# A change to a kernel

A Trainium2 kernel in raw Bass. Each change is traced through the code before it is run; then its result is given, and at the end why.

## The inputs

From the reference program:

~~~python
D_MODEL = 1024
BATCH = 1
SEQ = 256
DEPTH = 1
HEAD_DIM = 64
SB_HEADS = (D_MODEL // 2) // HEAD_DIM
DIFF_HEADS = (D_MODEL // 2) // (2 * HEAD_DIM)
SB_WIDTH = SB_HEADS * HEAD_DIM
DIFF_WIDTH = DIFF_HEADS * 2 * HEAD_DIM
MIX_WIDTH = SB_WIDTH + DIFF_WIDTH
IN_WIDTH = 3 * MIX_WIDTH
D_FF = -(-8 * D_MODEL // (3 * 256)) * 256
Q_BLOCK = 128
ROPE_THETA = 10000.0
NORM_EPS = 1e-6
SUBLN_EPS = 1e-5
DEPTH_2 = 2
N_Q_HEADS = 8
N_KV_HEADS = 2
Q_PER_KV = N_Q_HEADS // N_KV_HEADS
WINDOW = 128
ATTN_BLOCK = 128
ATTN_Q_WIDTH = N_Q_HEADS * HEAD_DIM
ATTN_KV_WIDTH = N_KV_HEADS * HEAD_DIM
N_RET_HEADS = 8
RET_KEY_DIM = 32
RET_VAL_DIM = 64
RET_CHUNK = 128
RET_QK_WIDTH = N_RET_HEADS * RET_KEY_DIM
RET_V_WIDTH = N_RET_HEADS * RET_VAL_DIM
D_FF_DENSE = 2816
N_EXPERTS = 8
TOP_K = 2
D_FF_EXPERT = 1408
N_DENSE_LAYERS = (DEPTH_2 + 1) // 2
N_MOE_LAYERS = DEPTH_2 // 2
IN_WIDTH_2 = sum(IN_SIZES)
DEEPNORM_ALPHA = (2 * DEPTH_2) ** 0.25
DEEPNORM_BETA = (8 * DEPTH_2) ** -0.25
def setup_inputs(seed=0):
    out = dict(first_inputs(seed))
    for name, value in second_inputs(seed + 1).items():
        if name != "x":
            out[name + "_2"] = value
    return out
def setup_inputs(seed=0):
    import zlib
    import numpy as np
    out = dict(_drawn_inputs(seed))
    spreads = {}
    factors = {'diff_q_norm_g': 4.317,
     'diff_k_norm_g': 5.42,
     'lambda_q1': 55.884,
     'lambda_k2': 2.822,
     'diff_subln_g': 4.792,
     'ffn_norm_g': 4.291,
     'ln_emb_g_2': 2.692,
     'ln_emb_b_2': 2.697,
     'b_gate_2': 52.355,
     'sink_logits_2': 61.75,
     'decay_fwd_2': 21.896,
     'decay_bwd_2': 22.016,
     'w_o_attn_2': 2.729,
     'router_b_2': 52.558}
    for name, (base, spread) in spreads.items():
        noise = np.random.default_rng([zlib.crc32(name.encode()), seed]).standard_normal(out[name].shape)
        drawn = base * np.exp(spread * noise) if base else spread * noise
        out[name] = jnp.asarray(drawn.astype(out[name].dtype))
    for name, factor in factors.items():
        out[name] = (out[name] * factor).astype(out[name].dtype)
    return out
~~~

## The kernel

This version passes the check below. Parts that the changes do not touch are left out, as marked.

~~~python
import math
from contextlib import ExitStack
import numpy as np
import concourse.bass as bass
from concourse import mybir
F32 = mybir.dt.float32
F32R = mybir.dt.float32r
U32 = mybir.dt.uint32
ALU = mybir.AluOpType
ACT = mybir.ActivationFunctionType
AX = mybir.AxisListType
P = 128
T = 256
TT = T // P
D = 1024
KT = D // P
# ... lines 17 to 27 left out
RING = 3
UNIT = 2048
BIG = 1.0e30
SCALE = 64 ** -0.5
# ... lines 32 to 37 left out
U_MIX = [U_FFN1 + 33, U_FFN1 + 33 + 27 + 33]
U_FFN2 = U_MIX[0] + 27
U_MOE = U_MIX[1] + 27
CHUNKS = [(0, 512), (512, 512), (1024, 384)]
DOWN_TILES = [(0, 4), (4, 4), (8, 3)]
EXPERT_UNITS = [(kind, c, half) for c in range(3) for kind in "GU" for half in range(2)] + \
    [("D", c, part) for part in range(3) for c in range(2)]
PER_EXPERT = len(EXPERT_UNITS)
RAW_MOE = 2 * RING
W_MOE = RING + 1
# ... lines 48 to 53 left out
Q_MIX = [Q_FFN1 + 22, Q_FFN1 + 22 + 27 + 22]
# ... lines 55 to 59 left out
HAS = {kind: [n for n, (k, _) in enumerate(IN1) if k == kind] for kind, _ in IN1}
ORDER1 = [("unit", 0), ("unit", 1), ("sb_z", 0), ("unit", 2), ("unit", 3), ("unit", 4), ("sb_cum", 0),
          ("unit", 5), ("unit", 6), ("sb_pv", 0), ("sb_z", 1), ("unit", 7), ("unit", 8),
          ("sb_cum", 1), ("rot", 0), ("unit", 9), ("sb_pv", 1), ("rot", 1), ("unit", 10), ("unit", 11), ("d_t", 0), ("d_s", 0),
          ("d_s", 1), ("wo_half", 0), ("d_p", 0), ("d_x", 0), ("d_p", 1), ("d_pv", 0), ("d_x", 1), ("d_pv", 1),
# ... lines 65 to 79 stand in the diff
PAIRS = [0, 7, 9, 11, 13, 15, 17]
CONSTS = {}
def constants():
# ... lines 83 to 104 left out
    at = 0
# ... lines 106 to 110 left out
def two_blocks(nc, A, const_dram, out):
    with ExitStack() as ctx:
        def sb(name, shape, dt=F32):
            return ctx.enter_context(nc.sbuf_tensor(name, shape, dt))
# ... lines 115 to 117 left out
        w_hi = sb("w_hi", [P, RING, UNIT], F32R)
        w_lo = sb("w_lo", [P, RING, UNIT], F32R)
        xt_hi = sb("xt_hi", [P, KT, T], F32R)
        xt_lo = sb("xt_lo", [P, KT, T], F32R)
        mt_hi = sb("mt_hi", [P, KT, T], F32R)
        mt_lo = sb("mt_lo", [P, KT, T], F32R)
# ... lines 124 to 132 left out
        ps = ctx.enter_context(nc.psum_tensor("ps", [P, 8, 512], F32))
        def table(name):
            at, n = CONSTS[name]
            return const[:, at:at + n]
        ident, later, ones, past, causal = (table(n) for n in ("ident", "later", "ones", "past", "causal"))
# ... lines 138 to 145 left out
        def tiny(at, n):
            return small[:, at:at + n]
# ... lines 148 to 157 left out
        def over(name, parent_at, at, n, dt=F32R):
# ... lines 159 to 192 left out
        gates = area(5888, TT, 2048)
        decay = area(9984, 8, 2, T)
# ... lines 195 to 200 left out
        y_mix = area(9984, 2, TT, D)
        merged = area(0, TT, D)
# ... lines 203 to 206 left out
        ss = tiny(32, 32)
        rs = tiny(64, 32)
        lam4 = tiny(96, 256).rearrange("p (v e) -> p v e", v=4)
        lam2 = tiny(352, 2)
        lam = tiny(354, 1)
        mx, nm, sums, rec = tiny(356, 8), tiny(364, 8), tiny(372, 8), tiny(380, 8)
# ... lines 213 to 220 stand in the diff
        logit = tiny(112, 16).rearrange("p (t n) -> p t n", t=TT)
        tw = tiny(128, 8).rearrange("p (t n) -> p t n", t=TT)
        idx_f = tiny(136, 16).rearrange("p (t n) -> p t n", t=TT)
        gate8 = tiny(152, 32).rearrange("p (a t n) -> p a t n", a=2, t=TT)
        sel8 = tiny(192, 32).rearrange("p (a t n) -> p a t n", a=2, t=TT)
        rank8 = tiny(224, 16).rearrange("p (t n) -> p t n", t=TT)
# ... lines 227 to 237 left out
        hi_ready, lo_ready, unit_used = sem("hi_ready"), sem("lo_ready"), sem("unit_used")
        evacuated = [sem("evacuated0"), sem("evacuated1")]
# ... lines 240 to 248 left out
        consts_landed, small1_landed = sem("consts_landed"), sem("small1_landed")
# ... lines 250 to 254 left out
        S = {}
        def ev(name):
            if name not in S:
                S[name] = sem(name)
            return S[name]
        block = ctx.enter_context(nc.Block())
        class Chain:
            def __init__(self, engine, step):
                self.engine, self.step, self.n = engine, step, 0
            def __call__(self, ins):
                self.n += 1
                ins.then_inc(self.step, 1)
                self.engine.wait_ge(self.step, self.n)
        def wait_evacuated(eng, q):
            eng.wait_ge(evacuated[q % 2], q // 2 + 1)
        def rows_place(e):
            return (2, 1) if e == EXPERTS + 2 else (e % 2, (e + 1) // 2)
        def k_major(w):
            return w.rearrange("(k p) n -> p k n", p=P)
        @block.sync
        def _(sp):
            sp.dma_start(x[:, 0, :], A["x"][0, 0:P, :]).then_inc(x_landed[0], 16)
            sp.dma_start(ident, const_dram[:, 0:P]).then_inc(ev("ident_landed"), 16)
            sp.dma_start(x[:, 1, :], A["x"][0, P:T, :]).then_inc(x_landed[1], 16)
# ... lines 279 to 283 left out
            def load(u, slot, first, second, width=1024):
                if not (isinstance(u, int) and u < RING):
                    sp.wait_ge(lo_ready, u - RING + 1)
# ... lines 287 to 327 left out
            def load_moe(m, e):
# ... lines 329 to 335 left out
                if kind == "D":
                    at, n = DOWN_TILES[part]
                    v = A["moe_w2_2"][0, e].rearrange("e (k p) n -> p (e k) n", p=P)[:, at:at + n, c * 512:(c + 1) * 512]
                else:
                    at, n = CHUNKS[c]
                    w = A["moe_w1_2" if kind == "G" else "moe_w3_2"]
                    v = w[0, e].rearrange("e (k p) n -> p (e k) n", p=P)[:, 4 * part:4 * part + 4, at:at + n]
                rows, width = v.shape[1], v.shape[2]
# ... lines 344 to 349 left out
            def load_spill(k):
# ... lines 351 to 353 left out
                ahead = 0 if k else W_MOE
# ... lines 355 to 370 left out
        def _(pool):
            def row(v, n):
                return v.rearrange("(a n) -> a n", a=1).partition_broadcast(P) if len(v.shape) == 1 else v.partition_broadcast(P)
# ... lines 374 to 377 left out
            def load_norm(n):
                if n:
                    pool.wait_ge(gb_used, n)
                for i, v in enumerate(norms[n]):
                    if v is not None:
                        pool.dma_start(gb[:, i, :], row(v, D)).then_inc(gb_landed, 16)
# ... lines 384 to 387 left out
            pool.wait_ge(unit_used, 2)
            for i, name in enumerate(("lambda_q1", "lambda_k1", "lambda_q2", "lambda_k2")):
                pool.dma_start(lam4[:, i, :], row(A[name][0], 64)).then_inc(small1_landed, 16)
# ... lines 391 to 403 stand in the diff
                    pool.dma_start(rb, row(A["router_b_2"][0], 8)).then_inc(ev("router_landed"), 16)
                for n in range(4):
                    if n:
                        wait_evacuated(pool, Q_MIX[l] + 2 * n + 9)
                        wait_evacuated(pool, Q_MIX[l] + 2 * n + 10)
                    pool.dma_start(b_row, row(A["b_gate_2"][l, n * 512:(n + 1) * 512], 512)).then_inc(ev("b_row"), 16)
# ... lines 410 to 418 left out
            TTo, TS, CP = nc.gpsimd.tensor_tensor, nc.gpsimd.tensor_scalar, nc.gpsimd.tensor_copy
# ... lines 420 to 456 left out
            for e in range(1, EXPERTS + SPILLS):
# ... lines 458 to 464 left out
                place, _ = rows_place(e)
# ... lines 466 to 468 left out
        def _(act):
# ... lines 470 to 536 left out
            def sb_z(g):
                act.wait_ge(ev("sb_z"), g + 1)
# ... lines 539 to 546 stand in the diff
            def sb_pv(g):
                act.wait_ge(ev("sb_pv"), g + 1)
                A_(mt_hi[:, 2 * g:2 * g + 2, :], ps[:, 6 + g, :].rearrange("p (k t) -> p k t", k=2), ACT.Copy).then_inc(ev("sb_mt_hi"), 1)
# ... lines 550 to 556 left out
            def d_t(_):
                for i in range(2):
                    act.wait_ge(ev("d_turned"), i + 1)
                    A_(dqkT[i], ps[:, 2 + 2 * i:4 + 2 * i, :].rearrange("p b (k t) -> p (b k) t", k=2), ACT.Copy).then_inc(ev("d_copied"), 1)
# ... lines 561 to 575 left out
            def wo(n):
# ... lines 577 to 582 left out
            tasks = {"unit": unit1, "sb_z": sb_z, "sb_cum": sb_cum, "sb_pv": sb_pv, "rot": rot, "d_t": d_t, "d_s": d_s,
# ... lines 584 to 617 left out
            def mixer(l):
                U, Q = U_MIX[l], Q_MIX[l]
# ... lines 620 to 631 left out
                def unit(n):
# ... lines 633 to 641 left out
                    else:
                        act.wait_ge(unit_used, U + n + 1)
                    done = evacuated[(Q + n) % 2]
                    if n in (2, 3):
                        A_(qaT[:, 2 * n - 4:2 * n - 2, :], two, ACT.Copy).then_inc(done, 1)
                    elif n == 4:
# ... lines 648 to 650 left out
                        A_(va, src[:, T:2 * T].rearrange("p (t c) -> p t c", t=2), ACT.Copy).then_inc(done, 1)
                    elif n == 5:
                        A_(qrT, two, ACT.Copy).then_inc(done, 1)
                    elif n == 6:
                        A_(krT, two, ACT.Copy, scale=32 ** -0.5).then_inc(done, 1)
                    if n != 8:
                        split_next(U + n)
                def sigmoid(c):
                    for n in (13, 14):
# ... lines 660 to 677 stand in the diff
                    for c in range(8):
                        A_(g_s[:, c // 2, c % 2, :], g_s[:, c // 2, c % 2, :], ACT.Exp, bias=nm[:, c:c + 1],
                           scale=SCALE, accum_out=sums[:, c:c + 1])
                    A_(rec, rec, ACT.Exp).then_inc(ev("g_exp"), 1)
                def gqa_t(g):
                    act.wait_ge(ev("g_turned"), 2 * l + g + 1)
                    A_(g_t, ps[:, 2:6, :].rearrange("p h (k t) -> p h k t", k=2), ACT.Copy).then_inc(ev("g_probsT"), 1)
                def gqa_out(_):
                    for b in range(2):
                        act.wait_ge(ev("attn_turned"), 2 * l + b + 1)
                        A_(mt_hi[:, 2 * b:2 * b + 2, :], ps[:, 2 + b, :].rearrange("p (k t) -> p k t", k=2), ACT.Copy).then_inc(ev("attn_hi"), 1)
                def ret_mean(b):
                    act.wait_ge(ev("ret_centred"), 2 * l + b + 1)
                    A_(y_sq[b], y_n[b], ACT.Square).then_inc(ev("ret_squared"), 1)
# ... lines 692 to 704 stand in the diff
                    split_to(U + 27, w_hi[:, (U + 27) % RING, :], U + 24)
                    take_turned(n, 0, 0)
                    split_to(U + 28, w_hi[:, (U + 28) % RING, :], U + 25)
                    take_turned(n, 0, 1)
                    split_to(U + 29, w_hi[:, (U + 29) % RING, :], U + 26)
                    take_root(n, 1)
                    for half in range(2):
# ... lines 712 to 724 stand in the diff
            norm(4, fetch=False)
            act.wait_ge(ev("router_landed"), 32)
            A_(rw[:, :, 0:8], rw_raw[:, :].rearrange("p (k n) -> p k n", n=8), ACT.Copy).then_inc(ev("router_hi"), 1)
            mixer(1)
            fetch_table(ACT.Exp)
            act.wait_ge(ev("top_diff"), 1)
            A_(tw[:, :, 0:1], tw[:, :, 0:1], ACT.Exp).then_inc(ev("top_exp"), 1)
            def split_moe(m):
                if m >= PER_EXPERT * PASSES:
                    return
                k, s, width = m % RAW_MOE, m % W_MOE, unit_width(m)
                before = (U_MOE + k) // RING if k < RING else 0
                act.wait_ge(raw_moe_landed[k], 32 * (before + m // RAW_MOE + 1))
                act.wait_ge(unit_used, U_MOE + m - W_MOE + 1 if m >= W_MOE else U_MIX[1] + 23)
                A_(wh_moe[s][:, 0:width], raw_moe[k][:, 0:width], ACT.Copy).then_inc(hi_ready, 1)
            def take_rows(e, half, bank):
                act.wait_ge(x_turned, 2 * e + half + 1)
                A_(xg_hi[e % 2][:, half * 512:half * 512 + 512], ps[:, bank, :], ACT.Copy).then_inc(xg_hi_ready, 1)
# ... lines 743 to 809 left out
        def _(dve):
            link = Chain(dve, dve_step)
            TTo, TS, STT, CP = nc.vector.tensor_tensor, nc.vector.tensor_scalar, nc.vector.scalar_tensor_tensor, nc.vector.tensor_copy
# ... lines 813 to 821 left out
            def low_of(dst_lo, dst_hi, bank, wait_for, count, done):
                dve.wait_ge(wait_for, count)
                TTo(dst_lo, ps[:, bank, :].rearrange("p (k t) -> p k t", k=2), dst_hi.bitcast(F32), ALU.subtract).then_inc(done, 1)
# ... lines 825 to 889 left out
            def first_norm():
# ... lines 891 to 908 left out
                TTo(w_lo[:, 0, 0:1024], raw[:, 0, 0:1024], w_hi[:, 0, 0:1024].bitcast(F32), ALU.subtract).then_inc(ev("first_lo"), 1)
# ... lines 910 to 915 left out
                TTo(w_lo[:, 0, 1024:2048], raw[:, 0, 1024:2048], w_hi[:, 0, 1024:2048].bitcast(F32), ALU.subtract).then_inc(lo_ready, 1)
            first_norm()
            for u in range(1, RING):
                split_lo(u, u)
# ... lines 920 to 926 stand in the diff
                    by_t = [table(n).rearrange("p (t e) -> p t e", t=TT) for n in ("cos", "sin")]
                    g = gq[:, i, :].unsqueeze(1).to_broadcast([P, TT, 64])
# ... lines 929 to 932 left out
                link(TTo(lam, lam2[:, 0:1], lam2[:, 1:2], ALU.subtract))
                link(TS(lam, lam, -1.0, -LAMBDA_INIT, ALU.mult, ALU.add))
                link(TS(gsub, gsub, 1.0 - LAMBDA_INIT, None, ALU.mult))
            def blocks(v):
                return v.rearrange("p h (b n) -> p h b n", n=P)[:, :, 0:3:2, :]
            mask4 = past.unsqueeze(1).unsqueeze(1).to_broadcast([P, 4, 2, P])
# ... lines 939 to 945 stand in the diff
                link(TS(s_a, ps[:, 2:6, 0:384], SCALE, 0.0, ALU.mult, ALU.min))
                link(TTo(s_a, s_a, s_c, ALU.subtract))
# ... lines 948 to 1013 left out
            def add_unit(u, q, n, alpha):
                dve.wait_ge(unit_used, u + 1)
                v = x[:, :, n * 256:(n + 1) * 256]
                STT(v, v, alpha, ps[:, q % 2, :].rearrange("p (t c) -> p t c", t=2), ALU.mult, ALU.add).then_inc(evacuated[q % 2], 1)
# ... lines 1018 to 1024 left out
            tasks = {"unit": unit1, "sb_z": sb_z, "sb_cum": sb_cum, "sb_pv": sb_pv, "rot": rot, "d_t": lambda n: None,
                     "d_s": d_s, "d_p": d_p, "d_x": lambda n: None, "d_pv": d_pv, "d_rows": d_rows, "d_norm": d_norm,
                     "wo_half": lambda n: None,
                     "wo": lambda n: add_unit(U_WO + n, 12 + n, n, 1.0)}
            for name, n in ORDER1:
                if (name, n) == ("sb_z", 0):
# ... lines 1031 to 1036 stand in the diff
                for j in range(2):
                    bank = (s0[1] + j) % 2
# ... lines 1039 to 1042 left out
                    TTo(h_lo_t[:, j, :], hid[:, j, :], h_hi_t[:, j, :].bitcast(F32), ALU.subtract).then_inc(evacuated[bank], 1)
                    split_lo(u + j + RING, (s0[0] + j) % RING)
                split_lo(u + 2 + RING, (s0[0] + 2) % RING)
            def add_acc(n, alpha):
                def part(t, c):
                    if (t, c) == (1, 1):
                        dve.wait_ge(unit_used, U_MIX[n])
# ... lines 1050 to 1071 left out
            def mixer(l):
                U, Q = U_MIX[l], Q_MIX[l]
                def unit(n):
                    if n in (12, 14, 16, 18):
                        c = (n - 12) // 2
                        dve.wait_ge(ev("b_row"), 16 * (4 * l + c + 1))
                        for t in range(TT):
                            if t:
                                dve.wait_ge(unit_used, U + n + 1)
                            else:
                                dve.wait_ge(ev("first_rows"), 7 * l + PAIRS.index(n - 1) + 1)
# ... lines 1083 to 1099 stand in the diff
                    two = decay[:, 2 * n:2 * n + 2]
                    link(TTo(two, two, on.unsqueeze(1).to_broadcast([P, 2, 2, T]), ALU.mult))
                def gqa_s(g):
# ... lines 1103 to 1107 left out
                        last = STT(g_s[:, h, :, :], dist, -SLOPES[4 * g + h] / SCALE,
                                   ps[:, 2 + h, :].rearrange("p (t k) -> p t k", t=TT), ALU.mult, ALU.add)
# ... lines 1110 to 1116 stand in the diff
                    TS(nm, mx, -1.0, None, ALU.mult)
                    TTo(rec.rearrange("p (h t) -> p h t", t=TT), sk, mh, ALU.subtract).then_inc(ev("g_max"), 1)
                    dve.wait_ge(ev("g_exp"), 2 * l + g + 1)
                    link(TTo(rec, rec, sums, ALU.add))
                    link(nc.vector.reciprocal(rec_all[:, 8 * g:8 * g + 8], rec))
# ... lines 1122 to 1142 left out
                def ret_mean(b):
# ... lines 1144 to 1148 left out
                    TTo(y_n[b], src, mean.unsqueeze(3).to_broadcast([P, 2 * TT, 4, 64]), ALU.subtract).then_inc(ev("ret_centred"), 1)
                def ret_var(b):
                    dve.wait_ge(ev("ret_squared"), 2 * l + b + 1)
                    link(nc.vector.tensor_reduce(ss[:, 0:16].rearrange("p (w h) -> p w h", h=4), y_sq[b], AX.X, ALU.add))
                    TS(ss[:, 0:16], ss[:, 0:16], 1.0 / 64, LN_EPS, ALU.mult, ALU.add).then_inc(ev("group_var"), 1)
                def ret_norm(b):
                    take_group_rstd(3 + 2 * l + b, 16)
                    g = sg[:, :, :, b * 256:b * 256 + 256].rearrange("p d t (h e) -> p (d t) h e", e=64)
                    r4 = rs[:, 0:16].rearrange("p (w h) -> p w h", h=4).unsqueeze(3).to_broadcast([P, 2 * TT, 4, 64])
                    link(TTo(y_n[b], y_n[b], r4, ALU.mult))
                    link(TTo(g, g, y_n[b], ALU.mult))
                    c = slice(b * 256, b * 256 + 256)
# ... lines 1161 to 1184 stand in the diff
                        dve.wait_ge(unit_used, U + 26 + c)
                    else:
                        dve.wait_ge(ev("out_done"), 2 * l + c + 1)
                    v = x[:, t, c * 512:(c + 1) * 512]
                    STT(v, v, ALPHA, ps[:, q % 2, :], ALU.mult, ALU.add).then_inc(evacuated[q % 2], 1)
                    wait_evacuated(dve, q)
                def out(_):
# ... lines 1192 to 1203 stand in the diff
            ffn(U_FFN2, Q_FFN2, H_FFN2)
            norm(4, ready=add_acc(1, ALPHA), after=[U_MIX[1] + 2])
            dve.wait_ge(ev("router_hi"), 1)
            TTo(rw[:, :, 8:16], rw_raw[:, :].rearrange("p (k n) -> p k n", n=8), rw[:, :, 0:8].bitcast(F32), ALU.subtract).then_inc(ev("router_split"), 1)
            norm(5, ready=mixer(1), early=[U_MOE])
            dve.wait_ge(xt_ready, 4 * 6)
            CP(ss[:, 0:1], ms[:, 1:2]).then_inc(ev("routing"), 1)
# ... lines 1211 to 1256 left out
            def split_moe(m):
                if m >= PER_EXPERT * PASSES:
                    return
                s, width = m % W_MOE, unit_width(m)
# ... lines 1261 to 1364 left out
        def _(pe):
            MM, TR = nc.tensor.matmul, nc.tensor.transpose
            def product(dst, a_hi, a_lo, b_hi, b_lo, start, stop):
                MM(dst, a_hi, b_hi, start=start, stop=False)
                MM(dst, a_hi, b_lo, start=False, stop=False)
                return MM(dst, a_lo, b_hi, start=False, stop=stop)
# ... lines 1371 to 1379 left out
            def tokens_still(s, t, dst, xh=xt_hi, xl=xt_lo, k0=0, nk=KT, step=256, col=0, width=256, start=True, stop=True):
                for k in range(nk):
                    w = slice(k * step + col, k * step + col + width)
                    tok = slice(t * P, (t + 1) * P)
                    last = product(dst, xh[:, k0 + k, tok], xl[:, k0 + k, tok], w_hi[:, s, w], w_lo[:, s, w], start and k == 0, stop and k == nk - 1)
                return last
            def keep_busy(bank, n):
                for _ in range(n):
                    MM(ps[:, bank, 0:P], ident, ident, start=True, stop=True)
# ... lines 1389 to 1392 left out
            def turn_half(n, rows, t, half):
                pe.wait_ge(rows_ready, 4 * n + 2 * t + half + 1)
                for k in range(4):
                    at = (4 * half + k) * P
# ... lines 1397 to 1514 left out
            def wo(n):
# ... lines 1516 to 1520 left out
                for t in range(TT):
                    for k in range(KT // 2 if n < 2 else 0, KT):
                        w = slice(k * 256, k * 256 + 256)
                        tok, s = slice(t * P, (t + 1) * P), u % RING
# ... lines 1525 to 1529 left out
            tasks = {"unit": unit1, "sb_z": sb_z, "sb_cum": sb_cum, "sb_pv": sb_pv, "rot": lambda n: None, "d_t": d_t,
# ... lines 1531 to 1534 left out
            def ffn_pair(u, s0, half_q, fresh=None):
# ... lines 1536 to 1546 left out
                def down(j, t):
                    tok = slice(t * P, (t + 1) * P)
# ... lines 1549 to 1558 left out
            def ffn(u0, q0, fresh):
# ... lines 1560 to 1569 left out
                def down(i, t, c):
# ... lines 1571 to 1573 left out
                    tok = slice(t * P, (t + 1) * P)
# ... lines 1575 to 1605 left out
            def mixer(l):
                U, Q = U_MIX[l], Q_MIX[l]
# ... lines 1608 to 1632 left out
                def unit(n):
# ... lines 1634 to 1651 left out
                def gqa_s(g):
# ... lines 1653 to 1664 left out
                def gqa_t(g):
# ... lines 1666 to 1671 left out
                def gqa_pv(g):
# ... lines 1673 to 1695 left out
                def ret_pv(h):
# ... lines 1697 to 1699 left out
                    if h == 4:
                        pe.wait_ge(ev("ret_centred"), 2 * l + 1)
# ... lines 1702 to 1704 left out
                    for way in range(2):
                        near, far = way, 1 - way
# ... lines 1707 to 1712 left out
                def ret_t(b):
# ... lines 1714 to 1716 left out
                    for k in range(2):
# ... lines 1718 to 1751 stand in the diff
                        q = Q + 23 + 2 * t + c
                        pe.wait_ge(lo_ready, U + 23 + n + 1)
                        if start:
                            wait_evacuated(pe, q - 2)
                        tok = slice(t * P, (t + 1) * P)
                        for k in range(4):
                            w = slice(k * 512, (k + 1) * 512)
                            last = product(ps[:, q % 2, :], xt_hi[:, 4 * half + k, tok], xt_lo[:, 4 * half + k, tok], hi[:, w], lo[:, w],
                                           start and k == 0, not start and k == 3)
                        return last
# ... lines 1762 to 1767 stand in the diff
                    part(0, 1, False).then_inc(unit_used, 1)
                    turn_half(3 + 2 * l, x, 0, 1)
                    part(3, 1, False).then_inc(unit_used, 1)
# ... lines 1771 to 1776 left out
                def route(t):
                    pe.wait_ge(ev("router_split"), 1)
                    tok = slice(t * P, (t + 1) * P)
                    for k in range(KT):
                        if k % 4 == 0:
                            pe.wait_ge(xt_ready, 4 * 5 + 2 * t + k // 4 + 1)
                        MM(ps[:, 6, 16 * t:16 * t + 16], xt_hi[:, k, tok], rw[:, k, :], start=k == 0, stop=False)
                        last = MM(ps[:, 6, 16 * t:16 * t + 16], xt_lo[:, k, tok], rw[:, k, :], start=False, stop=k == KT - 1)
                    if t:
# ... lines 1786 to 1797 stand in the diff
            mixer(1)
            keep_busy(7, 10)
# ... lines 1800 to 1826 left out
            def scatter(e, c, stop=False):
                pe.wait_ge(y_ready, 2 * e + c + 1)
                pe.wait_ge(pick_ready, e + 1)
                for t in range(TT):
                    tok, v, dst = slice(t * P, (t + 1) * P), slice(c * 512, c * 512 + 512), ps[:, 4 + 2 * t + c, :]
# ... lines 1832 to 1834 left out
            def expert(e):
# ... lines 1836 to 1870 left out
                def down(p):
                    _, c, part = EXPERT_UNITS[p]
# ... lines 1873 to 1878 left out
                    for j in range(n):
                        at = (first + j) * P
# ... lines 1881 to 1967 left out
~~~

## The check

Each version is built for the chip and then run in the instruction-level simulator with its race detector on. The run must end, and the outputs must be finite and agree with the reference within bounds. A version can fail by a data race, a semaphore race, a deadlock, NaN or inf, wrong values, a read of memory that it has not written, or a refusal by the build. The simulator fills memory that was never written with NaN and refuses most reads of bytes that still belong to an earlier tile.

## Change 1, to the kernel above

~~~diff
--- before.py
+++ after.py
@@ -65,15 +65,19 @@
           ("d_rows", 0), ("wo_half", 1), ("d_norm", 0),
           ("wo", 0), ("wo", 1), ("wo", 2), ("wo", 3)]
 ORDER2 = [("unit", 0), ("unit", 1), ("unit", 2), ("unit", 3), ("unit", 4), ("gqa_s", 0), ("unit", 5),
-          ("log_decay", 0), ("decay", 3), ("unit", 6), ("gqa_t", 0), ("unit", 7), ("gqa_s", 1), ("gqa_pv", 0), ("unit", 8), ("unit", 9),
+          ("decay", 3), ("unit", 6), ("gqa_t", 0), ("unit", 7), ("gqa_s", 1), ("gqa_pv", 0), ("unit", 8), ("unit", 9),
           ("gqa_t", 1), ("unit", 10), ("gqa_pv", 1), ("gqa_rows", 0), ("unit", 11), ("gqa_out", 0),
           ("decay", 0), ("unit", 12), ("ret_s", 0), ("decay", 1), ("ret_s", 1), ("unit", 13), ("ret_pv", 0), ("ret_s", 2),
           ("decay", 2), ("unit", 14), ("ret_pv", 1), ("ret_s", 3), ("unit", 15), ("ret_pv", 2), ("ret_s", 4),
           ("sigmoid", 0), ("ret_pv", 3), ("ret_mean", 0), ("unit", 16), ("ret_var", 0), ("ret_s", 5), ("ret_pv", 4),
           ("unit", 17), ("ret_norm", 0), ("ret_s", 6), ("ret_pv", 5), ("ret_s", 7), ("unit", 18), ("ret_pv", 6),
-          ("sigmoid", 1), ("ret_pv", 7), ("ret_mean", 1), ("ret_t", 0), ("ret_var", 1), ("ret_norm", 1), ("ya", 0), ("ya", 1),
-          ("ya_out", 0), ("ret_t", 1), ("next", 19), ("ya_out", 1), ("next", 20), ("yr", 0), ("next", 21), ("yr", 1),
-          ("merge", 0), ("merge", 1), ("next", 22), ("out", 0)]
+          ("sigmoid", 1), ("ret_pv", 7), ("ret_mean", 1), ("ret_t", 0), ("ret_var", 1), ("ret_norm", 1)]
+END2_PE = [("ya", 0), ("ya", 1), ("yr_near", (0, 0)), ("ret_t", 1), ("yr_near", (0, 1)), ("yr_far", (0, 0)), ("yr_far", (0, 1)),
+           ("yr_near", (1, 0)), ("yr_far", (1, 0)), ("merge", 0), ("merge", 1), ("yr_near", (1, 1)), ("merge", 2), ("yr_far", (1, 1)),
+           ("out", 0)]
+END2_ACT = [("ret_t", 1), ("next", 19), ("next", 20), ("merge", 0), ("merge", 1), ("next", 21), ("merge", 2), ("next", 22), ("out", 0)]
+END2_DVE = [("ya_out", 0), ("ret_t", 1), ("next", 19), ("ya_out", 1), ("next", 20), ("yr", 0), ("yr", 1), ("merge", 0), ("merge", 1),
+            ("yr", 2), ("merge", 2), ("next", 21), ("yr", 3), ("next", 22), ("out", 0), ("merge", 3)]
 AT = ORDER2.index(("gqa_s", 1))
 ORDER2_ACT = ORDER2[:AT] + [("unit", 8), ("gqa_s", 1)] + [step for step in ORDER2[AT + 1:] if step != ("unit", 8)]
 MIX_COLS = [1792, 1792, 0, 256, 512, 768, 1024, 1280, 1280] + [2304 + (n - 9) // 2 * 512 for n in range(9, 19)]
@@ -213,8 +217,8 @@
         d_mx, d_nm, d_sums, d_rec = [mx, tiny(732, 8)], [nm, tiny(740, 8)], [sums, tiny(748, 8)], [rec, tiny(756, 8)]
         rec_all = tiny(388, 16)
         sink = tiny(404, 8)
-        lg = tiny(412, 16)
-        lg_t = tiny(428, 48).rearrange("p (a n) -> p a n", a=3)
+        lg_all = sb("lg_all", [P, 5 * 32])[:, :].rearrange("p (a n) -> p a n", a=5)
+        lg_raw, lg_e, lg_one, lg_fix, lg = (lg_all[:, a, :] for a in range(5))
         gq = tiny(476, 128).rearrange("p (a n) -> p a n", a=2)
         gsub = tiny(604, 128)
         top8 = tiny(96, 16).rearrange("p (t n) -> p t n", t=TT)
@@ -391,13 +395,14 @@
             pool.dma_start(gq[:, 0, :], row(A["diff_q_norm_g"][0], 64)).then_inc(small1_landed, 16)
             pool.dma_start(gq[:, 1, :], row(A["diff_k_norm_g"][0], 64)).then_inc(small1_landed, 16)
             pool.dma_start(gsub, row(A["diff_subln_g"][0], P)).then_inc(small1_landed, 16)
+            for l in range(2):
+                pool.dma_start(lg_raw[:, 16 * l:16 * l + 8], row(A["decay_fwd_2"][l], 8)).then_inc(small1_landed, 16)
+                pool.dma_start(lg_raw[:, 16 * l + 8:16 * l + 16], row(A["decay_bwd_2"][l], 8)).then_inc(small1_landed, 16)
             load_norm(1)
             load_norm(2)
             for l in range(2):
                 pool.wait_ge(rows_ready, 4 * (2 + 2 * l) + 4)
                 pool.dma_start(sink, row(A["sink_logits_2"][l], 8)).then_inc(ev("mix_small"), 16)
-                pool.dma_start(lg_t[:, 0, 0:8], row(A["decay_fwd_2"][l], 8)).then_inc(ev("mix_small"), 16)
-                pool.dma_start(lg_t[:, 0, 8:16], row(A["decay_bwd_2"][l], 8)).then_inc(ev("mix_small"), 16)
                 load_norm(3 + 2 * l)
                 if l == 0:
                     pool.dma_start(rw_raw[:, :].rearrange("p (k n) -> p k n", n=8), k_major(A["router_w_2"][0])).then_inc(ev("router_landed"), 16)
@@ -539,8 +544,15 @@
                 if g:
                     act.wait_ge(ev("sb_pv"), g)
                 link(A_(s_c, ps[:, 2:6, 0:384], ACT.Abs, scale=SCALE))
+                if g:
+                    act.wait_ge(small1_landed, 16 * 11)
+                    link(A_(lg_e, lg_raw, ACT.Abs))
+                    A_(lg_e, lg_e, ACT.Exp, scale=-1.0).then_inc(ev("lg_exp"), 1)
                 link(A_(s_c, s_c, ACT.Exp, scale=-1.0))
                 A_(s_c, s_c, ACT.Ln, bias=1.0).then_inc(ev("sb_ln"), 1)
+                if g:
+                    act.wait_ge(ev("lg_plus"), 1)
+                    A_(lg, lg_one, ACT.Ln).then_inc(ev("lg_ln"), 1)
             def sb_cum(g):
                 act.wait_ge(ev("sb_sum"), g + 1)
                 A_(s_c, s_a, ACT.Exp).then_inc(ev("sb_exp"), 1)
@@ -660,18 +672,12 @@
                         wait_evacuated(act, Q + n + 4 * c)
                     g = gates[:, :, c * D:(c + 1) * D]
                     A_(g, g, ACT.Sigmoid).then_inc(ev("gate_ready"), 1)
-                def log_decay(_):
-                    act.wait_ge(ev("mix_small"), 16 * 3 * (l + 1))
-                    link(A_(lg_t[:, 1, :], lg_t[:, 0, :], ACT.Abs))
-                    A_(lg_t[:, 1, :], lg_t[:, 1, :], ACT.Exp, scale=-1.0).then_inc(ev("lg_exp"), 1)
-                    act.wait_ge(ev("lg_one"), l + 1)
-                    A_(lg, lg_t[:, 2, :], ACT.Ln).then_inc(ev("lg_ln"), 1)
                 def decays(n):
-                    act.wait_ge(ev("lg_ready"), l + 1)
+                    act.wait_ge(ev("lg_ready"), 1)
                     ahead = table("ahead").rearrange("p (d i) -> p d i", d=2)
                     for h in (2 * n, 2 * n + 1):
                         for way in range(2):
-                            last = A_(decay[:, h, way, :], ahead[:, way, :], ACT.Exp, scale=lg[:, way * 8 + h:way * 8 + h + 1])
+                            last = A_(decay[:, h, way, :], ahead[:, way, :], ACT.Exp, scale=lg[:, 16 * l + way * 8 + h:16 * l + way * 8 + h + 1])
                     last.then_inc(ev("decay_exp"), 1)
                 def gqa_s(g):
                     act.wait_ge(ev("g_max"), 2 * l + g + 1)
@@ -692,13 +698,15 @@
                 def ret_t(b):
                     act.wait_ge(ev("ret_turned"), 2 * l + b + 1)
                     A_(mt_hi[:, 4 + 2 * b:6 + 2 * b, :], ps[:, 2 + b, :].rearrange("p (k t) -> p k t", k=2), ACT.Copy).then_inc(ev("ret_hi"), 1)
-                def merge(c):
-                    for b in (2 * c, 2 * c + 1):
-                        act.wait_ge(ev("merged_turned"), 4 * l + b + 1)
-                        A_(xt_hi[:, 2 * b:2 * b + 2, :], ps[:, 2 + b, :].rearrange("p (k t) -> p k t", k=2), ACT.Copy).then_inc(ev("merged_hi"), 1)
+                def merge(i):
+                    c, t = i // 2, i % 2
+                    act.wait_ge(ev("merged_turned"), 4 * l + i + 1)
+                    A_(xt_hi[:, 4 * c:4 * c + 4, t * P:(t + 1) * P], ps[:, 2 + 2 * t + c, :].rearrange("p (k s) -> p k s", k=4),
+                       ACT.Copy).then_inc(ev("merged_hi"), 1)
                 def out(_):
-                    act.wait_ge(ev("merged_rows"), 2 * l + 2)
+                    act.wait_ge(ev("merged_rows"), 4 * l + 4)
                     split_to(U + 26, wo_hi, U + 23)
+                    merge(3)
                     fetch_table(ACT.Sqrt)
                     n = 3 + 2 * l
                     take_root(n, 0)
@@ -712,13 +720,13 @@
                         take_turned(n, 1, half)
                 def nothing(n):
                     pass
-                tasks = {"unit": unit, "log_decay": log_decay, "decay": decays, "gqa_s": gqa_s, "gqa_t": gqa_t,
+                tasks = {"unit": unit, "decay": decays, "gqa_s": gqa_s, "gqa_t": gqa_t,
                          "gqa_pv": lambda g: g or split_next(U + 8), "gqa_rows": nothing, "gqa_out": gqa_out, "ret_s": nothing, "ret_pv": nothing,
                          "sigmoid": sigmoid, "ret_mean": ret_mean, "ret_norm": nothing, "ret_t": ret_t,
                          "ret_var": lambda b: root(3 + 2 * l + b, ss[:, 0:16], rs[:, 0:16]),
                          "ya": nothing, "ya_out": nothing, "yr": nothing, "next": lambda n: split_next(U + n),
                          "merge": merge, "out": out}
-                for name, n in ORDER2_ACT:
+                for name, n in ORDER2_ACT + END2_ACT:
                     tasks[name](n)
             mixer(0)
             ffn(U_FFN2, Q_FFN2, H_FFN2)
@@ -920,7 +928,7 @@
             turns = [tuple(gb[:, 1, (2 * i + c) * P:(2 * i + c + 1) * P].rearrange("p (t e) -> p t e", t=TT) for c in range(2))
                      for i in range(2)]
             def mixing_weights():
-                dve.wait_ge(small1_landed, 16 * 7)
+                dve.wait_ge(small1_landed, 16 * 11)
                 link(TTo(lam4[:, 0:3:2, :], lam4[:, 0:3:2, :], lam4[:, 1:4:2, :], ALU.mult))
                 nc.vector.tensor_reduce(lam2, lam4[:, 0:3:2, :], AX.X, ALU.add).then_inc(ev("lam_sums"), 1)
                 for i, (cos, sin) in enumerate(turns):
@@ -939,7 +947,19 @@
             causal4 = causal.unsqueeze(1).unsqueeze(1).to_broadcast([P, 4, 2, P])
             def unit1(n):
                 split_next(U_IN1 + n)
+            def log_decays():
+                dve.wait_ge(ev("lg_ln"), 1)
+                link(TS(lg_fix, lg_one, -1.0, -1.0, ALU.add, ALU.mult))
+                link(TTo(lg_fix, lg_e, lg_fix, ALU.add))
+                link(nc.vector.reciprocal(lg_one, lg_one))
+                link(TTo(lg_fix, lg_fix, lg_one, ALU.mult))
+                link(TTo(lg, lg, lg_fix, ALU.add))
+                link(TS(lg_raw, lg_raw, 0.0, None, ALU.min))
+                TTo(lg, lg_raw, lg, ALU.subtract).then_inc(ev("lg_ready"), 1)
             def sb_z(g):
+                if g:
+                    dve.wait_ge(ev("lg_exp"), 1)
+                    TS(lg_one, lg_e, 1.0, None, ALU.add).then_inc(ev("lg_plus"), 1)
                 dve.wait_ge(ev("sb_ln"), g + 1)
                 if g:
                     dve.wait_ge(ev("sb_acc"), g)
@@ -1031,6 +1051,8 @@
                     dve.wait_ge(consts_landed, 16)
                 if (name, n) == ("rot", 0):
                     mixing_weights()
+                if (name, n) == ("wo", 1):
+                    log_decays()
                 tasks[name](n)
             residual_whole(Q_FFN1)
             def ffn_pair(u, s0, h):
@@ -1083,17 +1105,6 @@
                             bank = (Q + n - 1 + t) % 2
                             TTo(gates[:, t, c * 512:(c + 1) * 512], ps[:, bank, :], b_row, ALU.add).then_inc(evacuated[bank], 1)
                     split_next(U + n)
-                def log_decay(_):
-                    dve.wait_ge(ev("lg_exp"), l + 1)
-                    TS(lg_t[:, 2, :], lg_t[:, 1, :], 1.0, None, ALU.add).then_inc(ev("lg_one"), 1)
-                    dve.wait_ge(ev("lg_ln"), l + 1)
-                    link(TS(ss[:, 0:16], lg_t[:, 2, :], -1.0, -1.0, ALU.add, ALU.mult))
-                    link(TTo(ss[:, 0:16], lg_t[:, 1, :], ss[:, 0:16], ALU.add))
-                    link(nc.vector.reciprocal(rs[:, 0:16], lg_t[:, 2, :]))
-                    link(TTo(ss[:, 0:16], ss[:, 0:16], rs[:, 0:16], ALU.mult))
-                    link(TTo(lg, lg, ss[:, 0:16], ALU.add))
-                    link(TS(lg_t[:, 0, :], lg_t[:, 0, :], 0.0, None, ALU.min))
-                    TTo(lg, lg_t[:, 0, :], lg, ALU.subtract).then_inc(ev("lg_ready"), 1)
                 def decays(n):
                     dve.wait_ge(ev("decay_exp"), 4 * l + (n + 1) % 4 + 1)
                     on = table("ahead_on").rearrange("p (d i) -> p d i", d=2)
@@ -1110,7 +1121,7 @@
                     link(last)
                     link(nc.vector.reduce_max(mx.rearrange("p (h t) -> p h t", t=TT), g_s, AX.X))
                     link(TS(mx, mx, SCALE, None, ALU.mult))
-                    dve.wait_ge(ev("mix_small"), 16 * 3 * (l + 1))
+                    dve.wait_ge(ev("mix_small"), 16 * (l + 1))
                     sk = sink[:, 4 * g:4 * g + 4].unsqueeze(2).to_broadcast([P, 4, TT])
                     mh = mx.rearrange("p (h t) -> p h t", t=TT)
                     link(TTo(mh, mh, sk, ALU.max))
@@ -1161,24 +1172,33 @@
                     TTo(sg[:, 0, :, c], sg[:, 0, :, c], sg[:, 1, :, c], ALU.add).then_inc(ev("ret_rows"), 1)
                 def ret_t(b):
                     low_of(mt_lo[:, 4 + 2 * b:6 + 2 * b, :], mt_hi[:, 4 + 2 * b:6 + 2 * b, :], 2 + b, ev("ret_hi"), 2 * l + b + 1, ev("ret_mt"))
-                def product_banks(n):
-                    return ps[:, 6:8, :] if n % 2 else ps[:, 0:2, :]
                 def ya_out(n):
                     q, c = Q + 19 + n, slice(n * 512, n * 512 + 512)
                     dve.wait_ge(unit_used, U + 19 + n + 1)
                     dve.wait_ge(ev("gate_ready"), 2 * l + 1)
-                    TTo(y_mix[:, 0, :, c], product_banks(n), gates[:, :, c], ALU.mult).then_inc(evacuated[q % 2], 1)
-                def yr(n):
+                    TTo(y_mix[:, 0, :, c], ps[:, 6 * n:6 * n + 2, :], gates[:, :, c], ALU.mult).then_inc(evacuated[q % 2], 1)
+                def yr(i):
+                    n, t = i // 2, i % 2
                     q, c = Q + 21 + n, slice(n * 512, n * 512 + 512)
-                    dve.wait_ge(unit_used, U + 21 + n + 1)
+                    if t:
+                        dve.wait_ge(unit_used, U + 21 + n + 1)
+                    else:
+                        dve.wait_ge(ev("yr_first"), 2 * l + n + 1)
                     dve.wait_ge(ev("gate_ready"), 2 * l + 2)
-                    TTo(y_mix[:, 1, :, c], product_banks(n), gates[:, :, D + n * 512:D + n * 512 + 512], ALU.mult).then_inc(evacuated[q % 2], 1)
-                    wait_evacuated(dve, q - 2)
-                    wait_evacuated(dve, q)
-                    TTo(merged[:, :, c], y_mix[:, 0, :, c], y_mix[:, 1, :, c], ALU.add).then_inc(ev("merged_rows"), 1)
-                def merge(c):
-                    for b in (2 * c, 2 * c + 1):
-                        low_of(xt_lo[:, 2 * b:2 * b + 2, :], xt_hi[:, 2 * b:2 * b + 2, :], 2 + b, ev("merged_hi"), 4 * l + b + 1, ev("merged_xt"))
+                    mixed = TTo(y_mix[:, 1, t, c], ps[:, (0 if n else 4) + t, :], gates[:, t, D + n * 512:D + n * 512 + 512], ALU.mult)
+                    if t:
+                        mixed.then_inc(evacuated[q % 2], 1)
+                        wait_evacuated(dve, q)
+                    else:
+                        link(mixed)
+                        wait_evacuated(dve, q - 2)
+                    TTo(merged[:, t, c], y_mix[:, 0, t, c], y_mix[:, 1, t, c], ALU.add).then_inc(ev("merged_rows"), 1)
+                def merge(i):
+                    c, t = i // 2, i % 2
+                    dve.wait_ge(ev("merged_hi"), 4 * l + i + 1)
+                    k, s = slice(4 * c, 4 * c + 4), slice(t * P, (t + 1) * P)
+                    TTo(xt_lo[:, k, s], ps[:, 2 + 2 * t + c, :].rearrange("p (k s) -> p k s", k=4), xt_hi[:, k, s].bitcast(F32),
+                        ALU.subtract).then_inc(ev("merged_xt"), 1)
                 def add_out(t, c):
                     q = Q + 23 + 2 * t + c
                     if t:
@@ -1192,12 +1212,12 @@
                     split_lo_to(U + 26, wo_hi, wo_lo)
                 def nothing(n):
                     pass
-                tasks = {"unit": unit, "log_decay": log_decay, "decay": decays, "gqa_s": gqa_s, "gqa_t": nothing,
+                tasks = {"unit": unit, "decay": decays, "gqa_s": gqa_s, "gqa_t": nothing,
                          "gqa_pv": nothing, "gqa_rows": gqa_rows, "gqa_out": gqa_out, "ret_s": ret_s, "ret_pv": nothing,
                          "sigmoid": nothing, "ret_mean": ret_mean, "ret_var": ret_var, "ret_norm": ret_norm, "ret_t": ret_t,
                          "ya": nothing, "ya_out": ya_out, "yr": yr, "next": lambda n: split_next(U + n), "merge": merge,
                          "out": out}
-                for name, n in ORDER2:
+                for name, n in ORDER2 + END2_DVE:
                     tasks[name](n)
                 return add_out
             norm(3, ready=mixer(0), early=[U_FFN2], after=[U_FFN2 + 1, U_FFN2 + 2])
@@ -1718,34 +1738,42 @@
                         for t in range(TT):
                             last = TR(ps[:, 2 + b, k * T + t * P:k * T + (t + 1) * P], sg[:, 0, t, (2 * b + k) * P:(2 * b + k + 1) * P], ident)
                     last.then_inc(ev("ret_turned"), 1)
-                def half_product(n):
+                def attn_product(n):
                     u, q = U + 19 + n, Q + 19 + n
                     if n == 0:
                         pe.wait_ge(ev("attn_mt"), 2 * l + 2)
-                    if n == 2:
-                        pe.wait_ge(ev("ret_mt"), 2 * l + 2)
-                    if n == 1:
+                    else:
                         pe.wait_ge(ev("ret_centred"), 2 * l + 2)
                     begin(u, q)
                     if n == 0:
                         wait_evacuated(pe, q - 1)
                     for t in range(TT):
-                        last = tokens_still(u % RING, t, ps[:, n % 2 * 6 + t, :], mt_hi, mt_lo, k0=n // 2 * 4, nk=4, step=512, width=512)
+                        last = tokens_still(u % RING, t, ps[:, 6 * n + t, :], mt_hi, mt_lo, nk=4, step=512, width=512)
                     last.then_inc(unit_used, 1)
-                def merge(c):
-                    if c:
-                        pe.wait_ge(ev("ret_centred"), 2 * l + 2)
-                        keep_busy(4, 7)
-                    pe.wait_ge(ev("merged_rows"), 2 * l + c + 1)
-                    for k in range(4 * c, 4 * c + 4):
-                        for t in range(TT):
-                            last = TR(ps[:, 2 + k // 2, k % 2 * T + t * P:k % 2 * T + (t + 1) * P], merged[:, t, k * P:(k + 1) * P], ident)
-                        if k % 2:
-                            last.then_inc(ev("merged_turned"), 1)
+                def yr_part(n, t, far):
+                    u, s = U + 21 + n, (U + 21 + n) % RING
+                    pe.wait_ge(lo_ready, u + 1)
+                    pe.wait_ge(ev("ret_mt"), 2 * l + far + 1)
+                    if n:
+                        wait_evacuated(pe, Q + 19)
+                    tok = slice(t * P, (t + 1) * P)
+                    for k in (2 * far, 2 * far + 1):
+                        w = slice(k * 512, (k + 1) * 512)
+                        last = product(ps[:, (0 if n else 4) + t, :], mt_hi[:, 4 + k, tok], mt_lo[:, 4 + k, tok], w_hi[:, s, w], w_lo[:, s, w],
+                                       k == 0, k == 3)
+                    if far:
+                        last.then_inc(unit_used if t else ev("yr_first"), 1)
+                def merge(i):
+                    c, t = i // 2, i % 2
+                    pe.wait_ge(ev("merged_rows"), 4 * l + i + 1)
+                    for k in range(4):
+                        at = (4 * c + k) * P
+                        last = TR(ps[:, 2 + 2 * t + c, k * P:(k + 1) * P], merged[:, t, at:at + P], ident)
+                    last.then_inc(ev("merged_turned"), 1)
                 def out(_):
                     places = [(w_hi[:, (U + n) % RING, :], w_lo[:, (U + n) % RING, :]) for n in (23, 24, 25)] + [(wo_hi, wo_lo)]
-                    keep_busy(7, 6)
-                    pe.wait_ge(ev("merged_xt"), 4 * l + 4)
+                    keep_busy(7, 4)
+                    pe.wait_ge(ev("merged_xt"), 4 * l + 3)
                     def part(n, t, start):
                         c, half = n // 2, n % 2
                         hi, lo = places[n]
@@ -1762,6 +1790,9 @@
                     for c in range(2):
                         part(2 * c, 0, True)
                         part(2 * c + 1, 0, False).then_inc(ev("out_done"), 1)
+                        if c == 0:
+                            merge(3)
+                    pe.wait_ge(ev("merged_xt"), 4 * l + 4)
                     part(1, 1, True).then_inc(unit_used, 1)
                     part(2, 1, True).then_inc(unit_used, 1)
                     turn_half(3 + 2 * l, x, 0, 0)
@@ -1786,12 +1817,12 @@
                         last.then_inc(ev("router_product"), 1)
                 def nothing(n):
                     pass
-                tasks = {"unit": unit, "log_decay": nothing, "decay": nothing, "gqa_s": gqa_s, "gqa_t": gqa_t, "gqa_pv": gqa_pv,
+                tasks = {"unit": unit, "decay": nothing, "gqa_s": gqa_s, "gqa_t": gqa_t, "gqa_pv": gqa_pv,
                          "gqa_rows": nothing, "gqa_out": gqa_out, "ret_s": ret_s, "ret_pv": ret_pv, "sigmoid": nothing,
                          "ret_mean": nothing, "ret_var": nothing, "ret_norm": nothing, "ret_t": ret_t,
-                         "ya": half_product, "ya_out": nothing, "yr": lambda n: half_product(2 + n), "next": nothing,
+                         "ya": attn_product, "yr_near": lambda nt: yr_part(*nt, 0), "yr_far": lambda nt: yr_part(*nt, 1),
                          "merge": merge, "out": out}
-                for name, n in ORDER2:
+                for name, n in ORDER2 + END2_PE:
                     tasks[name](n)
             mixer(0)
             ffn(U_FFN2, Q_FFN2, 3)
~~~

### Trace

1. Hunks in order.
- ORDER2 drops `log_decay` and its tail. END2_PE, END2_ACT and END2_DVE give each engine its own tail.
- `lg_all`, a new 640-byte SBUF tensor, replaces `lg_t` and `lg`.
- Pool: four decay DMAs move onto `small1_landed`; `mix_small` counts only the sink.
- ACT `sb_z(1)`: computes `lg_e` and `lg`, with `lg_exp`, `lg_plus`, `lg_ln`.
- ACT: `log_decay` removed, `decays` waits `lg_ready` 1, `merge(i)` per token tile, `merge(3)` inside `out`.
- DVE: `mixing_weights` counts 11, new `log_decays`, `sb_z(1)` makes `lg_one`, `gqa_s` waits 16*(l+1), `yr` and `merge` split in four.
- PE: `attn_product` (banks 0,1 and 6,7), `yr_part` (banks 4,5 and 0,1), `merge` (banks 2,4,3,5), and `out` starting on `merged_xt` 4l+3.

2. Decay preparation. Seven earlier DMAs plus four new ones give 16*11, and both waits use 11. ACT in `sb_z(1)` does Abs, linked, then Exp with `lg_exp`. DVE waits `lg_exp` and writes `lg_one` with `lg_plus`. Could the pair deadlock? ACT then issues `sb_ln` and waits for `lg_plus`; DVE gives `lg_plus` before it waits on `sb_ln`. There is no cycle. DVE `log_decays` waits `lg_ln`, which follows the ACT read of `lg_one`, before it overwrites `lg_one`. Each step is linked. `lg_raw` is rewritten only after `lg_ln`, which ACT issues after its linked Abs.

3. Values. `lg_all` has five rows of 32. Layer l reads `16 * l + way * 8 + h`, matching forward at 16l and backward at 16l+8. Both layers are computed once, so `lg_ready` reaches 1 and the wait is for 1.

4. Removed waits. The old block made ACT wait on `mix_small` and on DVE's mixer-time `lg_ready` before `decay(3)`. Could ACT now write `decay` too early? ACT has already run `gqa_s(0)`, which waits `g_max` 2l+1, given by DVE immediately before its old `log_decay`. That wait orders DVE's earlier work. The sink wait becomes 16*(l+1), equal to one DMA per layer.

5. Tail, PE against the others, for deadlock. `ya(0)` and `ya(1)` give `unit_used` U+20 and U+21. `next` 19 and 20 look like splits of U+22 and U+23 into the slots these free (the body of `split_next` is left out; the ring of three and the place list U+23..U+25 then U+26 fit). `yr_far(0,1)` gives U+22, which frees the slot for `next` 21. `yr_far(1,1)` gives U+23, which frees the slot for `next` 22. `yr_near(1,0)` needs `lo_ready` U+23, from `next` 19. DVE `yr(2)` waits `yr_first` 2l+2, from `yr_far(1,0)`, which stands ahead of PE `merge(0)`. No cycle shows.

6. Banks of the merges. `merge(0)` writes bank 2, last used by `ret_t(0)`; PE waited for `ret_mt` 2l+1. `merge(1)` writes bank 4, read by DVE `yr(0)`; `merged_rows` 4l+2 follows it. `merge(2)` writes bank 3, used by `ret_t(1)`; `yr_far` waited for `ret_mt` 2l+2. `merge(3)` writes bank 5, read by `yr(1)`; it waits `merged_rows` 4l+4. All four are ordered.

7. Banks of `yr`. n=0 uses 4 and 5 after `ya(1)` waited `ret_centred` 2l+2. n=1 uses 0 and 1 after `wait_evacuated(pe, Q + 19)`, given by `ya_out(0)`, which reads banks 0 and 1. On DVE, `yr(2)` reads bank 0 and `yr(3)` reads bank 1, through `(0 if n else 4) + t`.

8. Now `out`. After `keep_busy(7, 4)`, its first write is `part(0, 0, True)` into `ps[:, q % 2, :]` with q = Q+23. Its waits are `merged_xt` 4l+3, `lo_ready` U+24 and `wait_evacuated(pe, Q + 21)`. Do these cover both readers of banks 0 and 1?
- `merged_xt` 4l+3 is given by DVE `merge(2)`. END2_DVE reads `("yr", 2), ("merge", 2), ("next", 21), ("yr", 3)`, so it covers bank 0 and not bank 1.
- `lo_ready` U+24 would come from `next` 20, ahead of `yr(0)`.
- Q+21 is evacuated by `yr(1)`, a read of bank 5. The `yr(3)` read increments for q = Q+22, of the other parity.
So bank 1 stays open if Q+23 is odd.

9. Parity. Q_FFN1 itself is not printed. `Q_MIX = [Q_FFN1 + 22, Q_FFN1 + 22 + 27 + 22]` differ by 49, an odd number. Exactly one of the two mixers therefore has Q+23 odd, whatever Q_FFN1 is. With `wo` using q 12 to 15, Q_FFN1 would be 16, giving Q = 38 and Q+23 = 61: bank 1 in layer 0.

10. That mixer by hand. PE issues `yr_far(1,1)`, finishing bank 1 and giving `unit_used` U+23. It issues four `keep_busy` matmuls into bank 7, then possibly passes `merged_xt` 4l+3, since `merge(2)` was issued by PE before `yr_far(1,1)`. Then it starts a new group in bank 1. DVE, past `merge(2)`, does `next` 21 and then `yr(3)`: it waits `unit_used` U+23 and reads bank 1. The read follows `yr_far(1,1)`, but nothing places it before `part(0, 0)`. Before the change `out` waited for `merged_xt` 4l+4, and both old `yr` reads preceded DVE's merges, which closed this.

11. Could another wait save it? `merge(3)` on PE waits `merged_rows` 4l+4, but only after both c=0 parts. `part(2, 0)` waits Q+22, also later. `part(1, 0)` needs `lo_ready` U+25, likewise after `part(0, 0)` has written. No printed wait closes it. The Trainium skill's page "PSUM — Partial Sum Buffer" says that a TensorE write and a VectorE access of one bank and quadrant at once is a collision, even at different addresses.

12. Remaining places. `keep_busy(7, 4)` is ordered after `ya_out(1)`, which precedes `yr(0)` on DVE and so `merged_rows`. `merge(3)` fills xt columns of t=1 while t=0 parts read other columns; the t=1 parts wait `merged_xt` 4l+4. Both are sound. The 640 bytes of `lg_all` cannot be summed from the printed lines.

13. Weighing. The unordered pair is PE `part(0, 0)` writing bank 1 and DVE `yr(3)` reading it, present in one of the two mixers on every build. Wrong values could result, but the race detector should meet the pair first. Forecast: a data race on PSUM bank 1.

Verdict before the run: it fails with a data race (chance of passing: 5 in 100).

### Result

The version failed with a data race.

~~~text
PsumBankConflict: PSUM bank conflict (core 0): PE WRITE(ps) and the earlier DVE READ(ps) both use PSUM bank 1, partitions 0-31, and nothing orders them: the earlier instruction is DVE instruction #379 and engine PE is only synchronized with DVE instructions through #377.
Prior Instruction I-3850 : DVE TensorTensor wait:S[gate_ready]>=2 out=[dt.float32@scr_set+13568:[[16896, 128], [1, 512]]] in=[dt.float32@ps_set+512:[[4096, 128], [1, 512]], dt.float32@scr_set+9472:[[16896, 128], [1, 512]]] op=AluOpType.mult  update:S[evacuated0]++1
Current Instruction I-8218 :  PE Matmult wait:S[evacuated1]>=30 out=[dt.float32@ps_set+512:[[4096, 128], [1, 512]]] in=[dt.float32r@w_hi_set:[[6144, 128], [1, 512]], dt.float32r@xt_hi_set:[[2048, 128], [1, 128]]] start_tensor_calc=True stop_tensor_calc=False tile_size=(128, 128) tile_position=(0, 0) 
~~~

## Trying a fix

Steps 8 to 10 found this fault. PE I-8218 is `part(0, 0, True)`; its `evacuated1` >= 30 is `wait_evacuated(pe, q - 2)` with q = 61. DVE #379, I-3850, is `yr(3)` reading bank 1, counted on `evacuated0`. PE knows DVE only through #377.

~~~diff
--- before.py
+++ after.py
@@ -1775,4 +1775,5 @@
                     keep_busy(7, 4)
                     pe.wait_ge(ev("merged_xt"), 4 * l + 3)
+                    wait_evacuated(pe, Q + 22)
                     def part(n, t, start):
                         c, half = n // 2, n % 2
~~~

The added wait is for the increment that `yr(3)` attaches to its bank 1 read, so `part(0, 0)` follows it in both mixers. No cycle arises: `yr(3)` needs `unit_used` U+23 and `next` 21, both fed by PE work before `out`. The count is the one `part(2, 0)` already awaits. `merge(3)` still overlaps the first parts. The remaining risk is a fault in layer 1 or in left-out lines that this stop hid. Chance of passing: 85 in 100.

The patched version passed the check.

The run confirms that waiting for Q+22 orders `yr(3)` before `out`; nothing was run on a chip. It cures layer 0's race. In layer 1, Q+23 = 110 takes bank 0, so the wait is more order than needed there: that mixer gives up a sound overlap of the bank 1 read in `yr(3)` with the c=0 parts. "`merge(3)` still overlaps the first parts" is inexact: PE issues `merge(3)` after both c=0 parts. That `next` 21 closes no cycle rests on the left-out `split_next`.

## Why change 1 failed

Rule, from the message and the PSUM page of the Trainium skill: two engines must be ordered per PSUM bank and quadrant.

On a chip (not run) the overlap can raise `PSUM_COLLISION`, and the new group can overwrite unread products.

The trace in hindsight. The forecast was right, and by the real cause. Steps 8 to 10 decided it.

Step 4 is false in "given by DVE immediately before its old `log_decay`": after `g_max`, DVE's `gqa_s(0)` still waits `g_exp`, adds `rec` and takes the reciprocal, and unit 5 follows. The removed wait was therefore not shown to be harmless there; the patched version, which keeps that removal, settles it for the simulator.

Step 5 leaned on the left-out `split_next`, and step 9's 16 on an inference that the message bears out. The patched version also answers the deadlock and space doubts for this check.

To carry over. When a wait is relaxed to an earlier count and a consumer's reads are split per tile, check which PSUM bank the last read uses against the bank of the next group's first write, computing the `q % 2` parity for each layer.
